# A change to a kernel

A Trainium2 kernel in Tile. Each change is traced through the code before it is run; then its result is given, and at the end why.

## The inputs

From the reference program:

~~~python
D_MODEL = 1024
BATCH = 1
SEQ = 512
DEPTH = 1
N_META = 16
EPS = 1e-6
D_FF = 2816
MLA_HEADS = 8
MLA_Q_RANK = 256
MLA_KV_RANK = 128
MLA_NOPE = 64
MLA_ROPE = 32
MLA_V = 64
ROPE_THETA = 10000.0
Q_BLOCK = 128
GDN_HEADS = 8
GDN_DK = 64
GDN_DV = 64
CONV_K = 4
CHUNK = 64
SPLITS = (MLA_Q_RANK, MLA_KV_RANK, MLA_ROPE,
          GDN_HEADS * GDN_DK, GDN_HEADS * GDN_DK, GDN_HEADS * GDN_DV,
          GDN_HEADS, GDN_HEADS, GDN_HEADS * GDN_DV,
          D_MODEL, D_MODEL)
D_IN = sum(SPLITS)
GDN_CONV_CH = 2 * GDN_HEADS * GDN_DK + GDN_HEADS * GDN_DV
HEAD_DIM = 64
D_MIX = D_MODEL
A_HEADS = D_MIX // 2 // HEAD_DIM
A_KV = A_HEADS // 4
B_HEADS = D_MIX // 2 // HEAD_DIM
B_KV = B_HEADS // 4
D_A = A_HEADS * HEAD_DIM
D_B = B_HEADS * HEAD_DIM
KV_A = A_KV * HEAD_DIM
KV_B = B_KV * HEAD_DIM
N_HEADS_TOTAL = A_HEADS + B_HEADS
SWA_WINDOW = 128
ATTN_BLOCK = 128
CMP_LEN = 32
CMP_STRIDE = 16
CMP_HIDDEN = 256
SEL_LEN = 64
SEL_TOPK = 16
NSA_WINDOW = 512
NSA_Q_CHUNK = 32
def setup_inputs(seed=0):
    out = dict(first_inputs(seed))
    for name, value in second_inputs(seed + 1).items():
        if name != "x":
            out[name + "_2"] = value
    return out
def setup_inputs(seed=0):
    import zlib
    import numpy as np
    out = dict(_drawn_inputs(seed))
    spreads = {}
    factors = {'ffn1_norm': 5.821,
     'mix_norm': 4.563,
     'q_norm': 8.0,
     'kv_norm': 8.0,
     'gdn_norm': 7.908,
     'ffn2_norm': 7.483,
     'final_norm': 2.902,
     'b_ada_2': 8.0,
     'norm_gain_2': 5.818,
     'b_nsa_gate_2': 8.0,
     'q_gain_a_2': 8.0,
     'k_gain_a_2': 8.0,
     'sinks_2': 49.783,
     'q_gain_b_2': 8.0,
     'k_gain_cmp_2': 8.0,
     'k_gain_sel_2': 8.0,
     'k_gain_win_2': 8.0,
     'cmp_pos_k_2': 8.0,
     'cmp_pos_v_2': 3.282,
     'w_cmp_k1_2': 5.766,
     'w_cmp_k2_2': 5.322,
     'rel_bias_2': 4.322}
    for name, (base, spread) in spreads.items():
        noise = np.random.default_rng([zlib.crc32(name.encode()), seed]).standard_normal(out[name].shape)
        drawn = base * np.exp(spread * noise) if base else spread * noise
        out[name] = __import__('jax').numpy.asarray(drawn.astype(out[name].dtype))
    for name, factor in factors.items():
        out[name] = (out[name] * factor).astype(out[name].dtype)
    return out
~~~

## The kernel

This version passes the check below. Parts that the changes do not touch are left out, as marked.

~~~python
import math
from contextlib import ExitStack
from itertools import chain
import numpy as np
import concourse.bass as bass
import concourse.tile as tile
from concourse import mybir
F32 = mybir.dt.float32
F32R = mybir.dt.float32r
U8 = mybir.dt.uint8
AF = mybir.ActivationFunctionType
ALU = mybir.AluOpType
# ... lines 13 to 15 left out
NM = 16
S = 512
NT = S + NM
D = 1024
KD = 8
FF = 2816
KF = FF // 128
HF = KF // 2
EPS = 1e-6
BIG = 1e30
# ... lines 26 to 28 left out
FULL = [(0, 512)]
# ... lines 30 to 36 left out
def _vec(v):
    return np.ascontiguousarray(v.reshape(-1, 128).T)
class Pack:
    def __init__(self):
        self.parts, self.at, self.n = [], {}, 0
    def add(self, name, a):
        a = np.asarray(a, np.float32).reshape(128, -1)
        self.at[name] = (self.n, a.shape[1])
        self.parts.append(a)
        self.n += a.shape[1]
# ... lines 47 to 53 left out
def shape_constants():
# ... lines 55 to 77 left out
    cmp_ = np.zeros((128, 4, 32), np.float32)
# ... lines 79 to 105 left out
def prep(inp):
# ... lines 107 to 118 left out
    seg["ba"] = np.concatenate([seg["b"], seg["a"], np.zeros((D, 48), w.dtype), kr, kr[:, 16:], kr[:, :16]], 1)
    blocks = []
    for n in WIN_ORDER:
        key = n.rstrip("0123456789")
        j = int(n[len(key):] or 0)
        blocks.append(seg[key][:, 128 * j:128 * j + 128].reshape(KD, 128, 128).transpose(1, 0, 2))
    a["win"] = np.ascontiguousarray(np.stack(blocks))
# ... lines 126 to 138 stand in the diff
    seg = {n: w[:, o[i]:o[i + 1]] for i, n in enumerate(names)}
    a["w2t"] = np.ascontiguousarray(np.concatenate([seg[n] for n in ["qa", "ka", "va", "ks", "vs", "qb", "kw", "vw", "gb"]], 1)
# ... lines 141 to 148 stand in the diff
    for n in ("ffn1_norm", "mix_norm", "q_norm", "kv_norm", "ffn2_norm"):
        v.add(n, _vec(f(n)[0]))
    v.add("final_norm", _vec(f("final_norm")))
# ... lines 152 to 158 stand in the diff
        v.add(n, np.concatenate([f(n)[0], f(n)[0]]))
    for n in "kv":
        v.add("pos" + n, f(f"cmp_pos_{n}_2")[0].reshape(16, 2, 64).transpose(1, 2, 0))
# ... lines 162 to 164 left out
    for i, c in enumerate(packs):
# ... lines 166 to 169 left out
def weave(main, side=(), rate=1.0, fill=(), fill_rate=0.0):
    side, due, fdue = iter(side), 0.0, 0.0
    for _ in main:
        due, fdue = due + rate, fdue + fill_rate
        while due >= 1:
            next(side, None)
            due -= 1
        while fdue >= 1:
            next(fill, None)
            fdue -= 1
    for _ in side:
        fdue += fill_rate
        while fdue >= 1:
            next(fill, None)
            fdue -= 1
def body(tc, A, out, VAT, CAT, tap=lambda name, ap: None):
    nc = tc.nc
    V, SC, G, T, SY = nc.vector, nc.scalar, nc.gpsimd, nc.tensor, nc.sync
    es = ExitStack()
    def pool(name, bufs=1, side="left", st=es, **k):
        return st.enter_context(tc.tile_pool(name=name, bufs=bufs, side=side, **k))
    def scope():
        st = ExitStack()
        es.callback(st.close)
        return st
# ... lines 195 to 197 left out
    wp = pool("weights")
    big = pool("big")
    sm = pool("small", 3)
# ... lines 201 to 205 left out
    C = lambda n: col(cst, CAT, n)
    W = lambda n, j=None: col(vec, VAT, n, j)
    ident, ones = C("ident"), C("ones")
    hst = scope()
    hp = pool("h", st=hst)
    hT = hp.tile([128, KD, NT], F32, name="hT")
    SY.dma_start(out=vec, in_=A["vec"])
    turn = {}
    ALL = "01234567"
    def bank(group=ALL):
        i = turn.get(group, 0)
        turn[group] = i + 1
# ... lines 218 to 224 stand in the diff
        def view(t, dims):
            t = t[:, :int(np.prod(dims))]
            return t.rearrange("p (a b) -> p a b", a=dims[0]) if len(dims) == 2 else t
        SY.dma_start(out=view(raw, shape[1:]), in_=src)
        pieces = [(0, shape[1:])]
        if len(shape) == 3 and shape[1] > 1:
            h = (shape[1] + 1) // 2
# ... lines 232 to 242 stand in the diff
                opened.append(split_weights(*feed.pop(0)))
            piece = next(opened[0], None)
            if piece is None:
                opened.pop()
                continue
            hi, lo, raw, w, views = piece
            SC.activation(hi[:, :w], raw, AF.Copy)
# ... lines 250 to 256 stand in the diff
            n = min(step, K - o)
            feed.append((src[:, o:o + n], (128, n, 128)))
    def split_x(hi, lo, src, scale=None):
        if scale is None:
            SC.activation(hi, src, AF.Copy)
            V.tensor_sub(lo, src, hi.bitcast(F32))
        else:
            SC.activation(hi, src, AF.Copy, scale=scale)
            V.scalar_tensor_tensor(lo, src, scale, hi.bitcast(F32), op0=ALU.mult, op1=ALU.subtract)
    def mm3(ps, wh, wl, xh, xl, start, stop):
        T.matmul(ps, lhsT=wh, rhs=xh, start=start, stop=False)
        T.matmul(ps, lhsT=wh, rhs=xl, start=False, stop=False)
        T.matmul(ps, lhsT=wl, rhs=xh, start=False, stop=stop)
    def parts(hi, lo, cols):
        return [(hi[:, :, o:o + w], lo[:, :, o:o + w]) for o, w in cols]
    def mm_steps(banks, K, xs):
        one = len(banks) > 1 and banks[0].tensor is banks[1].tensor
        k = 0
        while k < K:
            wh, wl = next_w()
# ... lines 277 to 286 left out
    def mm_block(*args):
        for _ in mm_steps(*args):
            pass
    def rpow(dst, src):
        G.tensor_tensor(out=dst, in0=src, in1=C("mhalf")[0:src.shape[0], 0:src.shape[1]], op=ALU.pow)
    def token_rsqrt(acc, blocks, nfeat, name, grp=ALL):
# ... lines 293 to 304 left out
    def rows(dst, r, meta, grp=ALL):
        dg = sm.tile([128, 4, 128], F32, tag="diag", name="diag", bufs=1)
        V.tensor_tensor(out=dg, in0=ident.unsqueeze(1).to_broadcast([128, 4, 128]),
                        in1=r[:, 0:4].unsqueeze(2).to_broadcast([128, 4, 128]), op=ALU.mult)
        p = bank(grp)
        T.matmul(p, lhsT=ones, rhs=dg.rearrange("p a b -> p (a b)"), start=True, stop=True)
        o = NM if meta else 0
        SC.activation(dst[:, o:o + S], p, AF.Copy)
        if meta:
            d2 = sm.tile([NM, NM], F32, tag="diag2", name="diag2", bufs=1)
            V.tensor_scalar(d2, ident[:NM, :NM], r[:NM, 4:5], None, op0=ALU.mult)
            p2 = bank(grp)
            T.matmul(p2[:, :NM], lhsT=ones[:NM, :], rhs=d2, start=True, stop=True)
            SC.activation(dst[:, 0:NM], p2[:, :NM], AF.Copy)
    def add_square(acc, src, first, tp):
        if first:
            SC.activation(acc, src, AF.Square)
        else:
# ... lines 323 to 340 stand in the diff
            gh = gp.tile([128, HF, n_tok], F32R, name="gh")
            gl = gp.tile([128, HF, n_tok], F32R, name="gl")
            turn[ALL] = 0
            for hf in range(2):
                late = None
                for m in range(HF):
                    pg = [bank() for _ in halves]
                    mm_block(pg, KD, xs)
                    if late:
                        next(sc, None)
                        late()
                    pu = [bank() for _ in halves]
                    mm_block(pu, KD, xs)
                    def gated(m=m, pg=pg, pu=pu):
                        g = tp.tile([128, n_tok], F32, tag="g", name="g")
                        u = tp.tile([128, n_tok], F32, tag="u", name="u")
                        t = tp.tile([128, n_tok], F32, tag="t", name="t")
                        for b, (o, w) in zip(pg, halves):
                            V.tensor_mul(g[:, o:o + w], b[:, :w], R[:, o:o + w])
                        SC.activation(t, g, AF.Tanh, scale=0.5)
                        for b, (o, w) in zip(pu, halves):
                            V.tensor_mul(u[:, o:o + w], b[:, :w], R[:, o:o + w])
                        V.scalar_tensor_tensor(g, t, 1.0, g, op0=ALU.add, op1=ALU.mult)
                        V.tensor_mul(u, u, g)
                        split_x(gh[:, m], gl[:, m], u)
                    if hf == m == 0:
                        sc, late = scales(), gated
                        next(sc)
                    else:
# ... lines 370 to 383 stand in the diff
    X = [None, None]
    for i in (1, 0):
        xp = pool(f"xg{i}", side="right", st=(xst, xbst)[i])
        X[i] = tuple(xp.tile([128, KD, HALVES[i][1]], F32R, name=f"x{c}{i}") for c in "hl")
# ... lines 388 to 393 stand in the diff
    for k0, n in ((0, 1), (1, 1), (2, 2), (4, 2), (6, 2)):
        SY.dma_start(out=hT[:, k0:k0 + n], in_=A["xT"][:, k0:k0 + n])
        if k0 in (0, 2):
            prefetch(1 + k0 // 2)
        for k in range(k0, k0 + n):
            split_all(k, "ffn1_norm")
    SY.dma_start(out=cst, in_=A["cst0"])
    def scales1():
        for k in range(KD):
            add_square(accq, hT[:, k], k == 0, sm)
# ... lines 404 to 410 stand in the diff
    for m in range(KD):
        split_all(m, "mix_norm")
        SY.dma_start(out=hD[:, m], in_=hT[:, m, NM:])
    tap("h1", hT)
    if tap("stop1", None):
        return es.close()
    hst.close()
    bD = dram.tile([16, 384], F32, name="bD")
    def distances(tp):
        c5 = tp.tile([128, 768], F32, name="c5", bufs=1)
        SY.dma_start(out=c5[:16], in_=A["cst3"][:16, 768:])
        oh = tp.tile([32, 768], F32, name="oh", bufs=1)
        SY.dma_start(out=oh, in_=A["cst3"][:32, 0:768])
        rel = tp.tile([32, 16], F32, name="rel", bufs=1)
        SY.dma_start(out=rel, in_=A["rel"])
# ... lines 426 to 429 left out
            V.tensor_add(c5[:16, a * 384:a * 384 + 384], p[:16, 0:384], c5[:16, a * 384:a * 384 + 384])
            yield
        for a in range(2):
# ... lines 433 to 439 stand in the diff
    for m in range(KD):
        feed_block(A["wo"][m], KD)
    feed_ffn("2")
    gst, mst, s2st, ost = scope(), scope(), scope(), scope()
    kp = pool("mixed", st=gst)
# ... lines 445 to 448 left out
    qh = kp.tile([128, 2, S], F32R, name="qh")
    ql = kp.tile([128, 2, S], F32R, name="ql")
    ch = kp.tile([128, NT], F32R, name="ch")
    cl = kp.tile([128, NT], F32R, name="cl")
# ... lines 453 to 461 left out
    XF = [(X[0][0][:, :, NM:], X[0][1][:, :, NM:]), X[1]]
    HF_ = [(0, 256), (256, 256)]
    def win(name, banks, tp, cin=None, half=None):
# ... lines 465 to 467 left out
        xs = X if every else XF if half is None else [XF[half]]
        if every or half is not None:
            pp = [bank(banks) for _ in xs]
        else:
            p = bank(banks)
            pp = [p[:, o:o + w] for o, w in HF_]
        yield from mm_steps(pp, KD, xs)
        yield True
        def scaled(dst, r=slice(0, 128)):
# ... lines 477 to 488 left out
            t = tp.tile([128, NT], F32, tag="ct", name="ct")
# ... lines 490 to 498 left out
        elif key == "z":
            zr = tp.tile([128, S], F32, tag="gr", name="zr")
            scaled(zr)
            t = tp.tile([128, S], F32, tag="gt", name="zt")
            SC.activation(t, zr, AF.Tanh, scale=0.5)
# ... lines 504 to 509 stand in the diff
            SC.activation(gr, gr, AF.Tanh, scale=0.5)
            SY.dma_start(out=thD[:, j + (8 if key == "gg" else 0), o:o + w], in_=gr)
    N_FIRST = 13
    RATE0, RATE1, RATE2, RATE3 = 0.8, 0.7, 1.5, 2.0
    with ExitStack() as st:
        tp = pool("conv_t", 2, side="right", st=st)
        cins = [tp.tile([128, NT + 3], F32, name=f"cin{i}", bufs=1) for i in range(3)]
# ... lines 517 to 540 left out
    hb = lambda ap, n=64: ap.unsqueeze(2).to_broadcast([ap.shape[0], ap.shape[1], n])
    v3 = lambda ap, n: ap.rearrange("p (a b) -> p a b", a=n)
    bk = {"side": "4567", "tree": ("2", "3")}
    def latent():
        grp = bk["side"]
        aq = sm.tile([128, NT], F32, tag="sq", name="aq", bufs=2)
        SC.activation(aq[:, :S], cq[:, 0], AF.Square)
        aq2 = sm.tile([128, NT], F32, tag="sq", name="aq2", bufs=2)
# ... lines 549 to 552 left out
        akv = sm.tile([128, NT], F32, tag="sq", name="akv", bufs=2)
# ... lines 554 to 579 left out
    SY.dma_start(out=cg, in_=A["cst1"])
# ... lines 581 to 604 left out
        V.tensor_scalar(beta, beta, 0.5, 0.5, op0=ALU.mult, op1=ALU.add)
        V.tensor_tensor(out=sa, in0=pv[:, :, 8:16], in1=bc4(W("dt_bias"), 5), op=ALU.add)
        yield
        SC.activation(e1, sa, AF.Abs)
        SC.activation(e1, e1, AF.Exp, scale=-1.0)
        V.tensor_scalar(e2, e1, 2.0, None, op0=ALU.add)
# ... lines 611 to 618 left out
        V.tensor_scalar(sa, sa, 0.0, None, op0=ALU.max)
        V.scalar_tensor_tensor(sa, se, 2.0, sa, op0=ALU.mult, op1=ALU.add)
# ... lines 621 to 634 left out
        gl = ge[:, 64:96].rearrange("p (b j r) -> p b j r", b=4, r=2)
# ... lines 636 to 640 left out
        V.tensor_scalar(hbeta, beta, 0.5, None, op0=ALU.mult)
# ... lines 642 to 645 left out
    def tl(nm, bufs=1, meta=False):
# ... lines 647 to 661 left out
        sq = tl("sqt")
# ... lines 663 to 692 left out
        todo = [("kT", kn, 2), ("nkT", nkb, 1)]
# ... lines 694 to 700 left out
        for nm, src, bufs in todo:
# ... lines 702 to 709 left out
    def tree_inputs(b, d, qs=(0, 1)):
# ... lines 711 to 753 left out
    def tree(b, d):
# ... lines 755 to 759 left out
        for lv in range(1, levels):
            last = lv == levels - 1
# ... lines 762 to 798 left out
    def scan(b, d):
# ... lines 800 to 836 left out
        sq = tl("sqt")
# ... lines 838 to 852 left out
        V.tensor_tensor(out=v3(ot, 8), in0=v3(ot, 8), in1=hb(rs[:, 0:8]), op=ALU.mult)
        yield
        p = bank(bk["side"])
        for j in range(4):
            T.transpose(p[:, j * 128:j * 128 + 128], ot[:, j * 128:j * 128 + 128], ident)
        V.tensor_tensor(out=og[:, :, b * 128:b * 128 + 128], in0=v3(p, 4), in1=zs[:, :, b * 128:b * 128 + 128], op=ALU.mult)
        yield
    D_ = {b: {} for b in (4, 0, 1, 2, 3)}
    side = chain(rates(), chunk_inputs(4, D_[4]), latent(), tree_inputs(4, D_[4]), tree(4, D_[4]), scan(4, D_[4]), chunk_inputs(0, D_[0]))
# ... lines 862 to 867 stand in the diff
        return es.close()
    bk.update(side="456", tree=("01", "23"))
    with ExitStack() as st:
        pools[True] = pool("gdn_b", 1, side="right", st=st)
        fill = gates(1, pools[True], "7")
        weave(tree_inputs(0, D_[0], (0,)), tree_inputs(0, D_[0], (1,)), 1.0, fill, RATE1)
        for b in range(4):
            side = [scan(b - 1, D_[b - 1])] if b else []
# ... lines 876 to 879 left out
        for _ in fill:
# ... lines 881 to 887 left out
    QB, SB, TB, OB = "01", "234", "56", "7"
# ... lines 889 to 893 left out
    SY.dma_start(out=causal, in_=A["cst2"][:, NT:])
    NK = 4
    Kh = [tq.tile([128, NT], F32R, name=f"Kh{i}", bufs=1) for i in range(NK)]
    Kl = [tq.tile([128, NT], F32R, name=f"Kl{i}", bufs=1) for i in range(NK)]
    split_x(Kh[0][64:128], Kl[0][64:128], krope[64:128])
    for i in range(1, NK):
        for t in (Kh, Kl):
            G.tensor_scalar(t[i][64:128], t[0][64:128].bitcast(F32), 1.0, 0.0, op0=ALU.mult, op1=ALU.add)
    wvh, wvl = next_w()
    for j, (o, n) in enumerate(XB + [MB]):
# ... lines 904 to 919 stand in the diff
        split_x(*Q[h], q)
# ... lines 921 to 927 stand in the diff
    def scores(hp, d):
        d["pn"] = []
        for h in (2 * hp, 2 * hp + 1):
            i3 = h % NK
            Qh, Ql = Q.pop(h)
            pn = mp.tile([128, 4, NT], F32, tag="pn", name="pn", bufs=4)
            d["pn"].append(pn)
            for i in (3, 2, 1, 0):
                nk = NM + 128 * (i + 1)
                parts = [(0, nk)] if nk <= 512 else [(0, 264), (264, 264)]
# ... lines 938 to 945 left out
                last = len(parts) - 1
# ... lines 947 to 953 left out
    def outputs(hp, d):
# ... lines 955 to 958 left out
        for par in range(2):
            pm = bank(TB)
# ... lines 961 to 1003 left out
    for hp in range(1, 4):
# ... lines 1005 to 1022 left out
    wst.close()
    tap("om", om)
    if tap("stop4", None):
        return es.close()
    x2st, h2st = scope(), scope()
    x2p = pool("xg2", side="right", st=x2st)
    xh = x2p.tile([128, KD, S], F32R, name="xh2")
# ... lines 1030 to 1035 stand in the diff
        mh, ml = tp.tile([128, KD, S], F32R, name="mh"), tp.tile([128, KD, S], F32R, name="ml")
        for j in range(4):
            split_x(omh[:, j], oml[:, j], om[:, j])
        for m in range(KD):
            ta = tp.tile([128, S], F32, tag="ta", name="ta", bufs=2)
            SY.dma_start(out=ta, in_=thD[:, m])
# ... lines 1042 to 1056 left out
    XS = [(128 * i, 128) for i in range(4)]
    def scales2():
        r = token_rsqrt(accq, XS, D, "r3", "6")
        yield
        rows(R, r, False, "7")
    tap("h2", h2)
    if tap("stop5", None):
# ... lines 1064 to 1098 stand in the diff
    tok(1536, 280)
    for i in range(2, 4):
        feed_block(A["w2f"][i], KD)
# ... lines 1102 to 1155 stand in the diff
        yield
        rows(accq, ssv[:, 4:8], False, "7")
        yield
        for m in range(KD):
            V.scalar_tensor_tensor(h2[:, m], h2[:, m], W("final_norm", m), accx, op0=ALU.mult, op1=ALU.mult)
            SY.dma_start(out=xD[:, m], in_=h2[:, m])
# ... lines 1162 to 1165 left out
    qan = bp.tile([128, 4, 512], F32, name="qan")
# ... lines 1167 to 1170 left out
    for t in VC:
        G.memset(t, 0.0)
    qga = bp.tile([128, 2], F32, name="qga")
    V.tensor_scalar(qga[:, 0:1], W("q_gain_a_2", 0), -0.125, None, op0=ALU.mult)
    V.tensor_scalar(qga[:, 1:2], W("q_gain_b_2", 0), -0.125, None, op0=ALU.mult)
    nsink = bp.tile([128, 8], F32, name="nsink")
    V.tensor_scalar(nsink, W("sinks_2"), -1.0, None, op0=ALU.mult)
# ... lines 1178 to 1188 stand in the diff
                    T.matmul(pp[tb][:, :n], lhsT=xl[:, k, t], rhs=wh[:, 0], start=False, stop=k == 7)
                yield
        def head_norm(ps, n):
            sq = tp.tile([128, 512], F32, tag="hsq", name="hsq")
            r = tp.tile([128, 16], F32, tag="hr", name="hr", bufs=4)
            o = 0
            for p in ps:
                w = p.shape[1]
                SC.activation(sq[:, o:o + w], p, AF.Square)
                o += w
            V.reduce_sum(r[:, 0:n], v3(sq[:, :o], n), axis=AX.X)
            V.tensor_scalar(r[:, 0:n], r[:, 0:n], 1.0 / 64, EPS, op0=ALU.mult, op1=ALU.add)
            rpow(r[:, 8:8 + n], r[:, 0:n])
            return r[:, 8:8 + n]
# ... lines 1203 to 1228 left out
        def post_kw(pp):
# ... lines 1230 to 1235 left out
            SC.activation(GB, GB, AF.Tanh, scale=0.5)
# ... lines 1237 to 1239 left out
            yield from keys(pp, 0, rr, kw)
            p = bank(TG)
            T.matmul(p[:, 0:96], lhsT=C("flip"), rhs=GB.rearrange("p a b -> p (a b)"), start=True, stop=True)
# ... lines 1243 to 1253 stand in the diff
            yield from mm_steps([p], KD, [(xh, xl)])
            kt = tp.tile([128, S], F32, tag="kt", name="kt")
            SC.activation(kt, p, AF.Copy)
            k2 = tp.tile([128, 2, S], F32, tag="kc2", name="kc2")
            G.memset(k2[64:128, :, S - 1:S], 0.0)
            for g in range(2):
                SY.dma_start(out=k2[0:64, g], in_=kt[64 * g:64 * g + 64])
                SY.dma_start(out=k2[64:128, g, 0:S - 1], in_=kt[64 * g:64 * g + 64, 1:S])
            w2 = tp.tile([128, 2, 64], F32, tag="wc2", name="wc2")
            SY.dma_start(out=w2, in_=A["wc2" + "kv"[i]])
            cmp_.append((k2, w2))
        def flat_c(i):
# ... lines 1266 to 1268 left out
            for g in range(2):
                src = cmp_[i][0][:, g].rearrange("p (n c s) -> p c n s", n=32, c=8, s=2)[:, :, :, 0]
                for u in range(2):
                    V.tensor_tensor(out=fl[:, 8 * u:8 * u + 8, g, 0:31], in0=src[:, :, u:u + 31],
                                    in1=hb(pos[:, 8 * u:8 * u + 8], 31), op=ALU.add)
                yield
            fh = tp.tile([128, 1024], F32R, tag="fh", name="fh")
            fo = tp.tile([128, 1024], F32R, tag="fo", name="fo")
# ... lines 1277 to 1309 stand in the diff
                        V.tensor_copy(VC[g][32 * j:32 * j + 32, j], p[32 * g:32 * g + 32, :64])
                yield
                return
            sq = tp.tile([64, 64], F32, tag="csq", name="csq")
            r = tp.tile([64, 4], F32, tag="cr", name="cr")
            SC.activation(sq, p[:64, :64], AF.Square, accum_out=r[:, 0:1])
            V.tensor_scalar(r[:, 1:2], r[:, 0:1], 1.0 / 64, EPS, op0=ALU.mult, op1=ALU.add)
            rpow(r[:, 2:3], r[:, 1:2])
            yield
            kd = tp.tile([64, 2, 64], F32, tag="kd", name="kd")
            for a in range(2):
                V.tensor_scalar(kd[:, a], p[:64, :64], r[:, 2:3], None, op0=ALU.mult)
            yield
            p = bank(TG)
            T.transpose(p[:, 0:64], kd.rearrange("p a b -> p (a b)"), ident[:64, :64])
            for g in range(2):
                split_x(KSh[g][:, 0:32], KSl[g][:, 0:32], p[:, 32 * g:32 * g + 32], W("k_gain_cmp_2", 0))
            yield
        def gate_z(i, grp):
            p = bank(grp)
            yield from mm_steps([p], KD, [(xh, xl)])
# ... lines 1331 to 1353 stand in the diff
    tap("qan", qan); tap("qbn", qbn); tap("zz", zz); tap("GB", GB)
    tap("ks0", KSh[0].bitcast(F32)); tap("ks1", KSh[1].bitcast(F32)); tap("vc0", VC[0]); tap("vc1", VC[1])
    if tap("stop8", None):
        return es.close()
    yst = scope()
    yp = pool("y", st=yst)
# ... lines 1360 to 1365 left out
    with ExitStack() as st:
        tp = pool("at_t", 1, st=st)
# ... lines 1368 to 1382 left out
        def queries_a(hp):
            p = queries(qan, hp)
            qh = tp.tile([128, S], F32R, tag="qs", name="qh", bufs=4)
            ql = tp.tile([128, S], F32R, tag="qs", name="ql", bufs=4)
            split_x(qh, ql, p, qga[:, 0:1])
            shared[hp] = qh, ql
        def queries_b(hp):
            p = queries(qbn, hp)
            qs = []
            for par in range(2):
                q = tp.tile([128, S], F32R, tag="qs", name="qs", bufs=4)
                hi, lo = rs[par], rs[1 - par]
# ... lines 1395 to 1398 left out
        def scores_a(hp, d):
# ... lines 1400 to 1406 left out
            qh, ql = shared[hp]
            for par in range(2):
# ... lines 1409 to 1416 left out
                for i in (3, 2, 1, 0):
# ... lines 1418 to 1420 left out
                    qs = slice(i * 128, i * 128 + 128)
                    p = bank(SG)
                    mm3(p[:, c0:256], qh[rs[par], qs], ql[rs[par], qs], KAh[g][rs[par], k0:k1], KAl[g][rs[par], k0:k1], True, True)
                    V.tensor_tensor_reduce(out=pn[:, i, c0:256], in0=p[:, c0:256], in1=ba_[par][:, c0:256], op0=ALU.add, op1=ALU.min,
                                           scale=1.0, scalar=nsink[:, h:h + 1], accum_out=mx[:, i:i + 1])
# ... lines 1426 to 1451 left out
        bias = [tp.tile([128, 512], F32, name=f"bias{i}") for i in range(4)]
# ... lines 1453 to 1579 left out
    feeds, A = {}, {}
# ... lines 1581 to 1583 left out
        A[name] = nc.dram_tensor(key, a.shape, mybir.dt.from_np(a.dtype), kind="ExternalInput").ap()
# ... lines 1585 to 1589 left out
~~~

## The check

Each version is built for the chip and then run in the instruction-level simulator with its race detector on. The run must end, and the outputs must be finite and agree with the reference within bounds. A version can fail by a data race, a semaphore race, a deadlock, NaN or inf, wrong values, a read of memory that it has not written, or a refusal by the build. The simulator fills memory that was never written with NaN and refuses most reads of bytes that still belong to an earlier tile. Tile gives a tile its slot at its first write; tiles of one tag take their slots in the order in which the code first writes them, while other ready work may be reordered; a deadlock over slots is found when the kernel is built. The race detector takes semaphore waits and drains, with what follows from them, as order. Queue order serves between TensorE's matmuls and transposes, except in the row-tile case below; on another engine it does not order a compute instruction's write after an earlier compute instruction's read, whatever the distance. It also counts as data races, when nothing orders them, two engines on one PSUM bank and 32-partition quadrant, reads included; two matmuls from different row tiles of one tiling mode into one bank and quadrant; and two Pool instructions in which different Q7 cores both read or both write the same 16 partitions, the cores being counted from each operand's start partition. A wait on an engine's compute instruction covers its earlier compute instructions. Most reads of SBUF or PSUM bytes last written under another tensor's name are refused, padding included.

## Change 1, to the kernel above

~~~diff
--- before.py
+++ after.py
@@ -126,13 +126,16 @@
     wq = f("w_uq")[0].reshape(256, 8, 96)
     wq = np.concatenate([wq, wq[:, :, 80:], wq[:, :, 64:80]], 2).reshape(2, 128, 1024)
     wk = f("w_ukv")[0].reshape(128, 8, 128)
-    a["wml"] = np.ascontiguousarray(np.stack([np.concatenate([wq[0, :, 256 * p:256 * p + 256], wq[1, :, 256 * p:256 * p + 256],
-                                                              wk[:, 2 * p, :64], wk[:, 2 * p + 1, :64]], 1) for p in range(4)]))
+    a["wml"] = np.ascontiguousarray(np.stack([np.stack([wq[0, :, 256 * p:256 * p + 128], wq[1, :, 256 * p:256 * p + 128],
+                                                        wk[:, 2 * p:2 * p + 2, :64].reshape(128, 128),
+                                                        wq[0, :, 256 * p + 128:256 * p + 256], wq[1, :, 256 * p + 128:256 * p + 256]], 1)
+                                              for p in range(4)]))
     a["wmv"] = np.ascontiguousarray(wk[:, :, 64:].reshape(128, 512))
     a["wmo"] = _cols(f("w_mla_o")[0], KD)
     a["wgo"] = _cols(f("w_gdn_o")[0], KD)
     a["wo"] = _cols(f("w_out")[0], KD)
-    a["wada"] = np.ascontiguousarray(f("w_ada_2")[0].reshape(KD, 128, 3072))
+    a["wada"] = np.ascontiguousarray(f("w_ada_2")[0].T.reshape(24, 128, D))
+    a["crow"] = np.ascontiguousarray(np.broadcast_to(f("c_2")[0][None], (128, D)))
     w = f("w_in_2")[0]
     o = np.cumsum([0, 512, 128, 128, 512, 512, 128, 128, 128, 128, 128, 128, 512, 24])
     names = ["qa", "ka", "va", "za", "qb", "kc", "vc", "ks", "vs", "kw", "vw", "zb", "gb"]
@@ -141,8 +144,8 @@
                                     .reshape(KD, 128, 512 * 3 + 280))
     a["w2f"] = _cols(np.concatenate([seg[n] for n in ["kc", "vc", "za", "zb"]], 1), 10)
     a["wo2"] = _cols(f("w_out_2")[0], KD)
+    a["wc1"] = np.ascontiguousarray(np.concatenate([f(f"w_cmp_{n}1_2")[0].reshape(16, 128, 256) for n in "kv"], 2).transpose(1, 0, 2))
     for n in "kv":
-        a["wc1" + n] = np.ascontiguousarray(f(f"w_cmp_{n}1_2")[0].reshape(16, 128, 256).transpose(1, 0, 2))
         a["wc2" + n] = np.ascontiguousarray(f(f"w_cmp_{n}2_2")[0].reshape(2, 128, 64).transpose(1, 0, 2))
     a["rel"] = np.ascontiguousarray(f("rel_bias_2"))
     v = Pack()
@@ -152,7 +155,6 @@
     v.add("conv", f("conv_w")[0].T.reshape(12, 128, 4).transpose(1, 0, 2))
     for n in ("a_log", "dt_bias", "sinks_2", "b_nsa_gate_2"):
         v.add(n, np.broadcast_to(f(n)[0][None], (128, f(n).shape[1])))
-    v.add("c", _vec(f("c_2")[0]))
     v.add("bada", _vec(f("b_ada_2")[0]))
     v.add("ng2", _vec(f("norm_gain_2")[0]))
     for n in ("gdn_norm", "q_gain_a_2", "k_gain_a_2", "q_gain_b_2", "k_gain_cmp_2", "k_gain_sel_2", "k_gain_win_2"):
@@ -218,7 +220,7 @@
         b = group[i % len(group)]
         return psum.tile([128, 512], F32, tag="b" + b, name="b" + b)
     feed, fed = [], []
-    HW = 640
+    HW = 512
     def split_weights(src, shape):
         n = int(np.prod(shape[1:]))
         raw = wp.tile([128, 1024], F32, tag="wraw", name="wraw", bufs=RAWS)
@@ -232,11 +234,16 @@
             pieces = [(0, (h, shape[2])), (h * shape[2], (shape[1] - h, shape[2]))]
         for o, dims in pieces:
             n = int(np.prod(dims))
-            hi = wp.tile([128, HW], F32R, tag="whi", name="whi", bufs=HALF)
-            lo = wp.tile([128, HW], F32R, tag="wlo", name="wlo", bufs=HALF)
+            made[0] += 1
+            more = extra[0] is not None and made[0] % (HALF + 1) == 0
+            hi, lo = [extra[0].tile([128, HW], F32R, tag=t + "x", name=t + "x", bufs=1) if more else
+                      wp.tile([128, HW], F32R, tag=t, name=t, bufs=HALF) for t in ("whi", "wlo")]
             yield hi, lo, raw[:, o:o + n], n, [view(t, dims) for t in (hi, lo)]
-    RAWS, HALF, AHEAD = 3, 3, 2
+    RAWS, HALF, AHEAD = 3, 4, 3
     opened = []
+    extra, made = [None], [0]
+    def close_extra():
+        extra[0] = None
     def prefetch(n):
         while len(fed) < n and (feed or opened):
             if not opened:
@@ -250,7 +257,7 @@
             V.tensor_sub(lo[:, :w], raw, hi[:, :w].bitcast(F32))
             fed.append(views)
     def next_w():
-        prefetch(AHEAD + 1)
+        prefetch(AHEAD + 1 + (extra[0] is not None))
         return fed.pop(0)
     def feed_block(src, K, step=8):
         for o in range(0, K, step):
@@ -323,18 +330,20 @@
             q = tp.tile([128, src.shape[1]], F32, tag="sq", name="sq", bufs=2)
             SC.activation(q, src, AF.Square)
             V.tensor_add(acc, acc, q)
+    N_ENDS = 3
+    ENDS = [(0, 256), (256, 256)]
     def feed_ffn(n):
         for hf in range(2):
             for m in range(HF):
                 for q in range(2):
                     feed_block(A["wgu" + n][hf * HF + m, q], KD, 8 if feed else 4)
-            for m in range(KD):
-                feed_block(A["wdn" + n][m, :, hf * HF:(hf + 1) * HF], HF)
+            for m in list(range(KD)) + (list(range(KD - N_ENDS, KD)) if n == "2" and hf == 1 else []):
+                feed_block(A["wdn" + n][m, :, hf * HF:(hf + 1) * HF], HF, 6)
     feed_ffn("1")
     GATES = [f"g{c}{i}" for c in "mg" for i in range(8)]
     for name in WIN_ORDER + GATES:
         feed_block(A["win"][WIN_ORDER.index(name)], KD)
-    def ffn(h, n_tok, halves, xs, scales, done, step=None):
+    def ffn(h, n_tok, halves, xs, scales, done, step=None, ends=()):
         with ExitStack() as st:
             gp = pool("ffn_g", st=st)
             tp = pool("ffn_t", 2, st=st)
@@ -370,14 +379,17 @@
                         late = gated()
                     if step:
                         step()
-                for m in range(KD):
-                    pd = [bank() for _ in halves]
-                    mm_block(pd, HF, parts(gh, gl, halves))
-                    for b, (o, w) in zip(pd, halves):
+                todo = [(m, halves) for m in range(KD)]
+                if hf == 1 and ends:
+                    todo = todo[:-N_ENDS] + [(m, [e]) for e in ends for m in range(KD - N_ENDS, KD)]
+                for m, cols in todo:
+                    pd = [bank() for _ in cols]
+                    mm_block(pd, HF, parts(gh, gl, cols))
+                    for b, (o, w) in zip(pd, cols):
                         hs = h[:, m, o:o + w]
                         V.scalar_tensor_tensor(hs, b[:, :w], 0.25, hs, op0=ALU.mult, op1=ALU.add)
                     if hf == 1:
-                        done(m, tp)
+                        done(m, tp, cols[0][0], sum(w for _, w in cols))
     R = big.tile([128, NT], F32, name="R")
     accq = big.tile([128, NT], F32, name="accq")
     xbst, xst = scope(), scope()
@@ -388,6 +400,8 @@
     def split_all(k, name):
         for (hi, lo), (o, w) in zip(X, HALVES):
             split_x(hi[:, k], lo[:, k], hT[:, k, o:o + w], W(name, k))
+    wxst = scope()
+    extra[0] = pool("weights_x1", side="right", st=wxst)
     warm = sm.tile([128, 8], F32, tag="tv", name="warm")
     V.memset(warm, 0.0)
     SC.activation(warm, warm, AF.Tanh)
@@ -404,7 +418,7 @@
         r = token_rsqrt(accq, XB + [MB], D, "r1", "6")
         yield
         rows(R, r, True, "7")
-    def next1(m, tp):
+    def next1(m, tp, o, w):
         add_square(accq, hT[:, m], m == 0, tp)
     ffn(hT, NT, HALVES, X, scales1, next1)
     hD = dram.tile([128, KD, S], F32, name="hD")
@@ -433,7 +447,7 @@
             SY.dma_start(out=bD[8 * a:8 * a + 8], in_=c5[8 * a:8 * a + 8, a * 384:a * 384 + 384])
     feed.append((A["wmv"], (128, 512)))
     for hp in range(4):
-        feed.append((A["wml"][hp], (128, 640)))
+        feed.append((A["wml"][hp], (128, 5, 128)))
     for w in ("wgo", "wmo"):
         for m in range(KD):
             feed_block(A[w][m], 4)
@@ -504,6 +518,8 @@
             V.scalar_tensor_tensor(zs[:, j], t, 1.0, zr, op0=ALU.add, op1=ALU.mult)
             G.tensor_scalar(zs[:, j], zs[:, j], W("gdn_norm", 0), 0.5, op0=ALU.mult, op1=ALU.mult)
         else:
+            if name == "gg6" and half == 0:
+                close_extra()
             o, w = HF_[half]
             gr = tp.tile([128, w], F32, tag="ga", name="gr", bufs=3)
             V.tensor_mul(gr, pp[0][:, :w], R[:, NM + o:NM + o + w])
@@ -862,6 +878,7 @@
     gates = lambda half, tp, banks: chain(*[win(n, banks, tp, None, half) for n in GATES])
     weave(chain(*[win(n, "01", gtp) for n in WIN_ORDER[N_FIRST:-16]], gates(0, gtp, "01")), side, RATE0)
     ost.close()
+    wxst.close()
     xst.close()
     tap("s2", s2); tap("krope", krope[64:128]); tap("ba", ba); tap("zs", zs)
     if tap("stop2", None):
@@ -904,16 +921,13 @@
         p = bank(ALL)
         mm3(p[:n], ch[:, o:o + n], cl[:, o:o + n], wvh, wvl, True, True)
         (V.tensor_copy if j % 2 else SC.copy)(Vt[:n, j], p[:n])
-    wm, Q = [None], {}
+    Q = {}
     def project(h):
         par = h % 2
-        if par == 0:
-            wm[0] = next_w()
-        wh, wl = wm[0]
+        wh, wl = next_w()
         p = bank(QB)
         for k in range(2):
-            c = slice(256 * k + 128 * par, 256 * k + 128 * par + 128)
-            mm3(p, wh[:, c], wl[:, c], qh[:, k], ql[:, k], k == 0, k == 1)
+            mm3(p, wh[:, k], wl[:, k], qh[:, k], ql[:, k], k == 0, k == 1)
         q = tq.tile([128, S], F32, tag="q", name="q")
         V.scalar_tensor_tensor(q, p, -(96.0 ** -0.5), tabk[:, NM:], op0=ALU.mult, op1=ALU.mult)
         Q[h] = tq.tile([128, S], F32R, tag="Qh", name="Qh"), tq.tile([128, S], F32R, tag="Ql", name="Ql")
@@ -921,7 +935,7 @@
         if par == 0:
             for o, w in [(0, 264), (264, 264)]:
                 p = bank(QB)
-                mm3(p[:, :w], wh[:, 512:640], wl[:, 512:640], ch[:, o:o + w], cl[:, o:o + w], True, True)
+                mm3(p[:, :w], wh[:, 2], wl[:, 2], ch[:, o:o + w], cl[:, o:o + w], True, True)
                 for a in range(2):
                     i = (h + a) % NK
                     split_x(Kh[i][0:64, o:o + w], Kl[i][0:64, o:o + w], p[64 * a:64 * a + 64, :w])
@@ -1030,6 +1044,7 @@
     xl = x2p.tile([128, KD, S], F32R, name="xl2")
     h2p = pool("h2", side="right", st=h2st)
     h2 = h2p.tile([128, KD, S], F32, name="h2")
+    extra[0] = pool("weights_x2", side="right", st=h2st)
     with ExitStack() as st:
         tp = pool("merge", 1, st=st)
         omh, oml = tp.tile([128, 4, S], F32R, name="omh"), tp.tile([128, 4, S], F32R, name="oml")
@@ -1064,35 +1079,42 @@
         return es.close()
     ast = scope()
     apl = pool("ada", side="right", st=ast)
-    madd = apl.tile([128, 3, 1024], F32, name="madd")
-    csil = apl.tile([128, 8], F32, name="csil")
-    SC.activation(csil, W("c"), AF.Tanh, scale=0.5)
+    mdp = pool("mod")
+    mod = mdp.tile([128, 24], F32, name="mod")
+    csil = apl.tile([128, D], F32, name="csil")
+    ct = apl.tile([128, D], F32, tag="wada", name="ct", bufs=3)
+    SY.dma_start(out=ct, in_=A["crow"])
+    SC.activation(csil, ct, AF.Tanh, scale=0.5)
     V.tensor_scalar(csil, csil, 0.5, 0.5, op0=ALU.mult, op1=ALU.add)
-    V.tensor_mul(csil, csil, W("c"))
-    ada_todo = [(k, q) for k in range(KD) for q in range(3)]
+    V.tensor_mul(csil, csil, ct)
+    ada_todo = list(range(24))
     def ada_step():
         if not ada_todo:
             return
-        k, q = ada_todo.pop(0)
-        raw = apl.tile([128, 1024], F32, tag="wada", name="wada", bufs=2)
-        SY.dma_start(out=raw, in_=A["wada"][k, :, q * 1024:(q + 1) * 1024])
-        if k == 0:
-            V.tensor_scalar(madd[:, q], raw, csil[:, 0:1], None, op0=ALU.mult)
-        else:
-            V.scalar_tensor_tensor(madd[:, q], raw, csil[:, k:k + 1], madd[:, q], op0=ALU.mult, op1=ALU.add)
-    mdp = pool("mod")
+        q = ada_todo.pop(0)
+        raw = apl.tile([128, D], F32, tag="wada", name="wada", bufs=3)
+        SY.dma_start(out=raw, in_=A["wada"][q])
+        V.tensor_tensor_reduce(out=raw, in0=raw, in1=csil, op0=ALU.mult, op1=ALU.add, scale=1.0, scalar=0.0,
+                               accum_out=mod[:, q:q + 1])
     accx = accq[:, :S]
     accf = mdp.tile([128, S], F32, name="accf")
-    def next2(m, tp):
-        add_square(accx, h2[:, m], m == 0, tp)
-        q = tp.tile([128, S], F32, tag="sq", name="sqf", bufs=2)
-        SC.activation(q, h2[:, m], AF.Square, scale=W("final_norm", m))
+    def next2(m, tp, o, w):
+        c = slice(o, o + w)
+        add_square(accx[:, c], h2[:, m, c], m == 0, tp)
+        q = tp.tile([128, S], F32, tag="sq", name="sqf", bufs=2)[:, :w]
+        SC.activation(q, h2[:, m, c], AF.Square, scale=W("final_norm", m))
         if m == 0:
             V.tensor_copy(accf, q)
         else:
-            V.tensor_add(accf, accf, q)
+            V.tensor_add(accf[:, c], accf[:, c], q)
+        if o and m < KD - 1:
+            next(halves2[0])
+        if m == KD - 1 and not o:
+            halves2.append(stats(0))
+            halves2.append(stats(1))
     tok = lambda c0, n: [feed.append((A["w2t"][2 * k:2 * k + 2, :, c0:c0 + n].rearrange("k p c -> p k c"), (128, 2, n)))
                          for k in range(4)]
+    tok(512, 512)
     tok(512, 512)
     for i in range(2):
         feed_block(A["w2f"][i], KD)
@@ -1102,54 +1124,70 @@
     tok(0, 512)
     for i in range(4):
         feed_block(A["w2f"][4 + i], KD)
-        for c in range(2):
-            c4 = 8 * (i % 2) + 4 * c
-            feed.append((A["wc1" + "kv"[i // 2]][:, c4:c4 + 4], (128, 4, 256)))
+        for c in range(4 * i, 4 * i + 4, 2):
+            feed.append((A["wc1"][:, c:c + 2], (128, 2, 512)))
     tok(1024, 512)
     for i in range(8, 10):
         feed_block(A["w2f"][i], KD)
     for m in range(KD):
         feed_block(A["wo2"][m], KD)
-    mod = mdp.tile([128, 24], F32, name="mod")
     g2 = mdp.tile([128, 8], F32, name="g2")
     hgate = mdp.tile([128, 8], F32, name="hgate")
-    def modulation(qs, p):
-        for q in qs:
-            T.matmul(p[:, q:q + 1], lhsT=madd[:, q // 8, (q % 8) * 128:(q % 8) * 128 + 128], rhs=ones[:, 0:1], start=True, stop=True)
     steps = []
     def step2():
         steps.append(1)
-        ada_step()
-        if len(steps) > 3:
+        if len(steps) > 2:
             ada_step()
-    ffn(h2, S, FULL, [(xh, xl)], scales2, next2, step2)
+            ada_step()
+        if len(steps) == HF:
+            modulated()
+    ssv = mdp.tile([128, 8], F32, name="ssv")
+    rf = mdp.tile([128, 8], F32, name="rf")
+    halves2 = []
+    def modulated():
+        V.tensor_add(mod, mod, W("bada"))
+        V.scalar_tensor_tensor(g2, mod[:, 8:16], 1.0, W("ng2"), op0=ALU.add, op1=ALU.mult)
+        V.tensor_mul(g2, g2, W("final_norm"))
+        V.tensor_scalar(hgate, mod[:, 16:24], 0.5, None, op0=ALU.mult)
+    def stats(e):
+        o, w = ENDS[e]
+        c = slice(o, o + w)
+        j0, j1 = slice(2 * e, 2 * e + 2), slice(4 + 2 * e, 6 + 2 * e)
+        p = bank("6")
+        for j in (2 * e, 2 * e + 1):
+            t = slice(128 * j, 128 * j + 128)
+            T.matmul(p[:, j:j + 1], lhsT=accx[:, t], rhs=ones[:, 0:1], start=True, stop=True)
+            T.matmul(p[:, 4 + j:5 + j], lhsT=accf[:, t], rhs=ones[:, 0:1], start=True, stop=True)
+        V.tensor_scalar(ssv[:, j0], p[:, j0], 1.0 / D, EPS, op0=ALU.mult, op1=ALU.add)
+        V.tensor_scalar(ssv[:, j1], p[:, j1], 1.0 / D, None, op0=ALU.mult)
+        V.scalar_tensor_tensor(ssv[:, j1], ssv[:, j0], EPS, ssv[:, j1], op0=ALU.mult, op1=ALU.add)
+        rpow(rf[:, j0], ssv[:, j1])
+        dg = sm.tile([128, 4, 128], F32, tag="diag", name="diag", bufs=1)[:, 0:2]
+        V.tensor_tensor(out=dg, in0=ident.unsqueeze(1).to_broadcast([128, 2, 128]),
+                        in1=rf[:, j0].unsqueeze(2).to_broadcast([128, 2, 128]), op=ALU.mult)
+        yield
+        p = bank("7")
+        T.matmul(p[:, :w], lhsT=ones, rhs=dg.rearrange("p a b -> p (a b)"), start=True, stop=True)
+        SC.activation(R[:, c], p[:, :w], AF.Copy)
+        yield
+        for m in range(KD):
+            a = sm.tile([128, NT], F32, tag="sq", name="hm", bufs=2)[:, :w]
+            if m % 2:
+                G.tensor_scalar(a, h2[:, m, c], g2[:, m:m + 1], 1.0, op0=ALU.mult, op1=ALU.mult)
+                G.tensor_tensor(out=a, in0=a, in1=R[:, c], op=ALU.mult)
+            else:
+                V.scalar_tensor_tensor(a, h2[:, m, c], g2[:, m:m + 1], p[:, :w], op0=ALU.mult, op1=ALU.mult)
+            SC.activation(xh[:, m, c], a, AF.Identity, bias=mod[:, m:m + 1])
+            V.scalar_tensor_tensor(xl[:, m, c], a, mod[:, m:m + 1], xh[:, m, c].bitcast(F32), op0=ALU.add, op1=ALU.subtract)
+            if m % 2:
+                yield
+    ffn(h2, S, FULL, [(xh, xl)], scales2, next2, step2, ENDS)
     tap("h3", h2)
     if tap("stop6", None):
         return es.close()
+    weave(halves2[0])
     bp = pool("b2")
-    pm, p = bank("5"), bank("6")
-    modulation(range(14), pm)
-    for j, (o, n) in enumerate(XS):
-        T.matmul(p[:, j:j + 1], lhsT=accx[:, o:o + n], rhs=ones[:, 0:1], start=True, stop=True)
-        T.matmul(p[:, 4 + j:5 + j], lhsT=accf[:, o:o + n], rhs=ones[:, 0:1], start=True, stop=True)
-    modulation(range(14, 24), pm)
-    ssv = bp.tile([128, 8], F32, name="ssv")
-    rf = bp.tile([128, 8], F32, name="rf")
-    V.tensor_scalar(ssv[:, 0:4], p[:, 0:4], 1.0 / D, EPS, op0=ALU.mult, op1=ALU.add)
-    V.tensor_scalar(ssv[:, 4:8], p[:, 4:8], 1.0 / D, None, op0=ALU.mult)
-    V.scalar_tensor_tensor(ssv[:, 4:8], ssv[:, 0:4], EPS, ssv[:, 4:8], op0=ALU.mult, op1=ALU.add)
-    rpow(rf[:, 4:8], ssv[:, 4:8])
-    V.tensor_add(mod, pm[:, 0:24], W("bada"))
-    V.scalar_tensor_tensor(g2, mod[:, 8:16], 1.0, W("ng2"), op0=ALU.add, op1=ALU.mult)
-    V.tensor_mul(g2, g2, W("final_norm"))
-    rows(R, rf[:, 4:8], False, "7")
-    V.tensor_scalar(hgate, mod[:, 16:24], 0.5, None, op0=ALU.mult)
     ast.close()
-    for m in range(KD):
-        a = sm.tile([128, NT], F32, tag="sq", name="hm", bufs=2)[:, :S]
-        V.scalar_tensor_tensor(a, h2[:, m], g2[:, m:m + 1], R[:, :S], op0=ALU.mult, op1=ALU.mult)
-        SC.activation(xh[:, m], a, AF.Identity, bias=mod[:, m:m + 1])
-        V.scalar_tensor_tensor(xl[:, m], a, mod[:, m:m + 1], xh[:, m].bitcast(F32), op0=ALU.add, op1=ALU.subtract)
     xD = dram.tile([128, KD, S], F32, name="xD")
     def residual():
         rpow(ssv[:, 4:8], ssv[:, 0:4])
@@ -1178,11 +1216,12 @@
     TG = "67"
     with ExitStack() as st:
         tp = pool("pr_t", 2, st=st)
-        def tok_group(n, pp, grp):
-            pp += [bank(grp) for _ in range(4)]
+        def tok_group(n, pp, grp, tbs=range(4)):
+            if not pp:
+                pp += [bank(grp) for _ in range(4)]
             for k in range(KD):
                 wh, wl = next_w()
-                for tb in range(4):
+                for tb in tbs:
                     t = slice(tb * 128, tb * 128 + 128)
                     T.matmul(pp[tb][:, :n], lhsT=xh[:, k, t], rhs=wh[:, 0], start=k == 0, stop=False)
                     T.matmul(pp[tb][:, :n], lhsT=xh[:, k, t], rhs=wl[:, 0], start=False, stop=False)
@@ -1243,11 +1282,14 @@
             V.tensor_copy(GB, v3(p[:, 0:96], 4))
             yield from keys_t(kw, KWh, KWl, 0, W("k_gain_win_2", 0))
         def post_q(pp, dst):
-            for tb in range(4):
-                r = head_norm([pp[tb]], 8)
-                yield
-                V.tensor_tensor(out=v3(dst[:, tb], 8), in0=v3(pp[tb], 8), in1=hb(r), op=ALU.mult)
-                yield
+            r = []
+            for tb in range(5):
+                if tb < 4:
+                    r.append(head_norm([pp[tb]], 8))
+                    yield
+                if tb:
+                    V.tensor_tensor(out=v3(dst[:, tb - 1], 8), in0=v3(pp[tb - 1], 8), in1=hb(r[tb - 1]), op=ALU.mult)
+                    yield
         cmp_ = []
         def raw_c(i):
             p = bank("45")
@@ -1277,33 +1319,34 @@
             split_x(fh, fo, fl.rearrange("p a b c -> p (a b c)"))
             cmp_[i] += (fh, fo)
             yield
-        def first_c(i):
+        def first_c(hd):
             p = bank("4")
-            fh, fo = cmp_[i][2:]
-            for c2 in range(8):
+            for c in range(16):
                 wh, wl = next_w()
-                for c in range(2):
-                    cc = 2 * c2 + c
-                    ls = slice(cc * 64, cc * 64 + 64)
-                    T.matmul(p[:64, :256], lhsT=fh[:, ls], rhs=wh[:, c], start=cc == 0, stop=False)
-                    T.matmul(p[:64, :256], lhsT=fh[:, ls], rhs=wl[:, c], start=False, stop=False)
-                    T.matmul(p[:64, :256], lhsT=fo[:, ls], rhs=wh[:, c], start=False, stop=cc == 15)
-                yield
-            hd = tp.tile([64, 256], F32, tag="hd", name="hd")
-            SC.activation(hd, p[:64, :256], AF.Tanh, scale=0.5)
-            V.scalar_tensor_tensor(hd, hd, 1.0, p[:64, :256], op0=ALU.add, op1=ALU.mult)
-            cmp_[i] += (hd,)
-        def second_c(i):
-            w2, hd = cmp_[i][1], cmp_[i][4]
+                ls = slice(c * 64, c * 64 + 64)
+                for i in range(2):
+                    cs = slice(256 * i, 256 * i + 256)
+                    for x, w, last in ((2, wh, False), (2, wl, False), (3, wh, c == 15 and i == 1)):
+                        T.matmul(p[:64, cs], lhsT=cmp_[i][x][:, ls], rhs=w[:, 0, cs], start=c == i == 0 and x == 2 and w is wh, stop=last)
+                yield
+            h = tp.tile([64, 512], F32, tag="hd", name="hd", bufs=1)
+            SC.activation(h, p[:64], AF.Tanh, scale=0.5)
+            V.scalar_tensor_tensor(h, h, 1.0, p[:64], op0=ALU.add, op1=ALU.mult)
+            hd.append(h)
+        def second_c(hd):
+            p = bank(TG)
+            for c in range(4):
+                T.transpose(p[:, c * 64:c * 64 + 64], hd[0][:, c * 128:c * 128 + 128], ident[:64, :64])
+            hT_ = tp.tile([128, 256], F32, tag="hdT", name="hdT", bufs=1)
+            SC.activation(hT_, p[:, 0:256], AF.Copy, scale=0.5)
+            yield
+            for i in (1, 0):
+                yield from second_of(i, hT_)
+        def second_of(i, hT_):
+            w2 = cmp_[i][1]
             p = bank(TG)
             for c in range(2):
-                T.transpose(p[:, c * 64:c * 64 + 64], hd[:, c * 128:c * 128 + 128], ident[:64, :64])
-            hT_ = tp.tile([128, 128], F32, tag="hdT", name="hdT")
-            SC.activation(hT_, p[:, 0:128], AF.Copy, scale=0.5)
-            yield
-            p = bank(TG)
-            for c in range(2):
-                T.matmul(p[:64, :64], lhsT=hT_[:, c * 64:c * 64 + 64], rhs=w2[:, c], start=c == 0, stop=c == 1)
+                T.matmul(p[:64, :64], lhsT=hT_[:, (2 * i + c) * 64:(2 * i + c) * 64 + 64], rhs=w2[:, c], start=c == 0, stop=c == 1)
             if i == 1:
                 for g in range(2):
                     for j in range(4):
@@ -1331,23 +1374,25 @@
             t = tp.tile([128, S], F32, tag="kt", name="zt")
             SC.activation(t, p, AF.Tanh, scale=0.5)
             V.scalar_tensor_tensor(zz[:, i], t, 1.0, p, op0=ALU.add, op1=ALU.mult)
-        def mixed():
-            for i in range(2):
-                f = first_c(i)
-                for j in range(2):
-                    yield from gate_z(2 + 2 * i + j, "5")
-                    for _ in range(4):
-                        next(f)
-                        yield
-                next(f, None)
+        def mixed(hd):
+            f = first_c(hd)
+            for j in range(4):
+                yield from gate_z(2 + j, "5")
+                for _ in range(4):
+                    next(f)
+                    yield
+            next(f, None)
         kv, kw, qa, qb = [], [], [], []
-        weave(tok_group(512, kv, "0123"))
+        weave(tok_group(512, kv, "0123", (0, 1)), halves2[1], 1.0)
+        weave(tok_group(512, kv, "0123", (2, 3)))
         weave(chain(raw_c(0), raw_c(1)), post_kv(kv), 2.4)
         weave(tok_group(280, kw, "0123"), chain(flat_c(0), flat_c(1)), 0.7)
         weave(chain(gate_z(0, "45"), gate_z(1, "45")), post_kw(kw), 1.3)
         weave(tok_group(512, qa, "0123"), residual(), 1.1)
-        weave(mixed(), post_q(qa, qan), 0.5)
-        weave(tok_group(512, qb, "0123"), chain(second_c(0), second_c(1)), 0.9)
+        hd = []
+        weave(mixed(hd), post_q(qa, qan), 0.5)
+        weave(tok_group(512, qb, "0123"), second_c(hd), 0.9)
+        close_extra()
         weave(chain(gate_z(6, "45"), gate_z(7, "45")), post_q(qb, qbn), 1.0)
     h2st.close()
     x2st.close()
~~~

### Trace

1. The hunks in order.
- `prep`: `wml` becomes [4][128,5,128], `wada` [24,128,1024], new `crow` [128,1024], joined `wc1` [128,16,512]; `"c"` leaves the pack.
- `split_weights`: `HW` 640 to 512, `HALF` 3 to 4, `AHEAD` 2 to 3; extra tags `whix`/`wlox`, one slot each, in a pool held by `extra[0]`.
- `feed_ffn`/`ffn`: `wdn` in steps of 6, the last three blocks twice for the second FFN; `ends` splits those blocks into column halves; `done` gains `o, w`.
- `wxst`, `close_extra` at `gg6` half 0; `project` takes one piece per head.
- Ada: `mod` [128,24] now filled column by column through `accum_out`; `csil` [128,1024]; tag `wada` with 3 slots.
- `next2`, `stats` (banks 6 and 7), `modulated`, `step2`; `R`, `accf`, `ssv`, `rf`, `g2`, `hgate`, `xh`, `xl`.
- Projections: `tok_group` in two halves, `post_q` staggered, `first_c`/`second_c` joined over k and v.

2. Do the `wml` pieces match their use? The stack holds planes q0 even, q1 even, k, q0 odd, q1 odd. The shape (128,5,128) gives `h = (5 + 1) // 2` = 3, so the pieces are planes 0..2 and 3..4. Head parity 0 reads `wh[:, 0]`, `wh[:, 1]` and `wh[:, 2]`; parity 1 reads planes 0 and 1 of its own piece. Widths are 384 and 256, under 512. The raw width 640 fits 1024. The calls of `project` are left out; taken in head order the pieces agree.

3. Do other pieces exceed 512? Eight planes of 128 split into 4 and 4, each 512. A six-plane `wdn` block splits into 3 and 3, and a five-plane one into 3 and 2. `wmv` is one piece of 512. `(128, 2, 512)` splits into single planes of 512, which `wh[:, 0]` and `w[:, 0, cs]` index. Closed.

4. Can a tile of `weights_x1` be read after `wxst.close()`? Pieces are counted by `made`.
- FFN 1: 44 `wgu` blocks, the first in steps of 4, give 43·2 + 4 = 90. Its 16 `wdn` blocks give 4 pieces each, 64. Total 154.
- `SPLITS` gives 20 non-gate blocks of 128 columns (cq 2, ckv 1, ba 1, q, k, v, z 4 each), plus 16 gates: 72 pieces. Half 0 therefore ends at piece 226.
- After `gg6` the popped count is 224, and `prefetch(AHEAD + 1 + 1)` followed by the pop leaves four ready, so `made` is 228.
- Extra tiles are multiples of 5. The last is 225, used by `gg7`, and 227 and 228 come from the ordinary tags. Then `extra[0] = None`.

The block count rests on `SPLITS`, since `WIN_ORDER` itself is left out; with it the close is safe.

5. Do the repeated down blocks match their feed? The feed holds m = 0..7, then 5, 6, 7. The loop takes `todo[:-N_ENDS]`, m = 0..4 over the full width, then 5, 6, 7 for the first half and 5, 6, 7 for the second. The sequences are equal.

6. Does `stats(0)` hold bank 7 while `ffn` wants it? With `FULL` each `bank()` call takes one ALL turn. Half 0 uses 22 + 8 = 30, and the up part of half 1 brings the count to 52. The down calls take turns 52 to 62. The last three are 60 (b4), 61 (b5) and 62 (b6). `next(halves2[0])` runs after m=5 and m=6 of the second end: the first opens bank 6, the second opens bank 7 after turn 61. Turn 62 takes b6, whose earlier `p` has had its last read in `ssv`. Bank 7 is not asked for until `weave(halves2[0])` has drained the generator. No slot cycle.

7. Do the single-column matmuls in `stats` disturb each other in bank 6? Each has `start=True, stop=True` and accumulates nothing. The Trainium skill's PSUM page says `first_mm` clears bits and not data, so finished columns stay. In `first_c` the only start is at `c == i == 0`, x == 2, `w is wh`; the i = 1 columns find clear bits and overwrite, the form that page allows for disjoint columns. Closed.

8. Is the ada arithmetic right? `w_ada.T.reshape(24,128,D)` puts output channel 128q+p at plane q, partition p. The product with silu(c), summed over 1024 columns, is `mod[p,q]`. `_vec` lays `bada` out alike. Each `ada_step` writes exactly one column: `accum_out=mod[:, q:q + 1]`.

9. When are all 24 columns of `mod` written, and when are they read? `FF // 128` = 22, so `HF` = 11. `if step: step()` stands in the body of `for m in range(HF)`, so `step2` runs 11 times in half 0 and 11 in half 1.
- Calls 1 and 2: `len(steps) > 2` is false, no column.
- Call 3: columns 0 and 1. Call 4: columns 2 and 3.
- Call 7: columns 8 and 9.
- Call 11: columns 16 and 17. Nine calls of two make 18 columns.

In that same call 11, `if len(steps) == HF: modulated()` is true. Columns 18 to 23 would be written by calls 12, 13 and 14.

10. Could anything else have filled columns 18..23 by then? `ada_todo = list(range(24))` is popped only by `ada_step`, which only `step2` calls. The old `modulation` matmuls are gone, and no memset of `mod` appears between its allocation and the `ffn` call, a span printed in full by the diff apart from a few `feed` lines around `tok`. Those omitted lines stand among weight feeds; the column writes are the pops alone. Tile orders a read after writes already traced, not after ones traced later, so reordering cannot supply them.

11. What does the read meet? The first instruction of `modulated` is `V.tensor_add(mod, mod, W("bada"))` over all 24 columns. It reads 24 bytes per partition that no instruction has written under the name `mod`. `mod` is in a left-side pool opened after `merge` has closed, where earlier phases kept their tiles. Bytes last written under another name are refused; if those bytes were untouched, they would hold NaN. Later `ada_step` calls would also overwrite columns 18..23 without `bada`, and `hgate` would stay as computed too early.

12. Remaining places. `g2` uses columns 8..15 and the biases columns 0..7, all complete by call 6, so those are sound. `stats` writes `R` after the last `gated` of half 1, so no gate loses its scale. `tok_group` with `tbs` (0, 1) needs token columns 0..255, ready from `stats(0)`; `stats(1)` is drained by the first weave before blocks 2 and 3. The extra `tok(512, 512)` matches the second pass. `second_c` transposes chunks 0..3, and `second_of` picks `2 * i + c` with the factor 0.5 kept in `hT_`.

13. Weighing. One fault stands, present on every schedule: `modulated()` at call 11 reads six columns of `mod` whose writers come at calls 12 to 14. The forecast is a refused read of unwritten or foreign bytes at that `tensor_add`.

Verdict before the run: it reads memory that it has not written, or goes out of bounds (chance of passing: 3 in 100).

### Result

The version read memory that it had not written, or went out of bounds.

~~~text
RuntimeError: Attempt to read data for sbuf tensor mod_11057 (id: 1348) accessed memory that's potentially conflicting with
  - zs_4631 (line 459, 
~~~

## Trying a fix

Steps 9 to 11 found this fault. The refused tensor, `mod_11057` (id 1348), is the `mod` that `modulated()` reads whole at call `HF`; `zs_4631`, with its line 459, is the earlier owner of the bytes. The message is cut after that line. The call has to move to call 14, `HF + 3`.

~~~diff
--- before.py
+++ after.py
@@ -1140,5 +1140,5 @@
             ada_step()
             ada_step()
-        if len(steps) == HF:
+        if len(steps) == HF + 3:
             modulated()
     ssv = mdp.tile([128, 8], F32, name="ssv")
~~~

Calls 3 to 14 write two columns each, which makes all 24 before `modulated()` runs in call 14. `step2` is called 22 times, so the call is reached, still before the down blocks and `stats(0)` need `g2`, and no later write touches `mod`. No space or bank is added. The risk left is a second fault in the split `stats`, the extra weight pools or the joined compression, all of which run after the old stopping point or rest on left-out lines. Chance of passing: 85 in 100.

The patched version passed the check.

The pass confirms that `modulated()` came too early and that the rest meets this check; the patched version was not run on a chip. The patch cures the fault and gives up nothing of the change. The cause says "has to move to call 14", but any call from 14 to 22 comes after the last column and before `stats(0)`. A test that `ada_todo` has run empty would also serve if it lets `modulated()` run only once; at calls 15 to 22 it would hold again, and each repeat would add `bada` to `mod` once more. The try also says that the down blocks need `g2`: they do not read it, and those of half 0 run before call 12. In the printed lines only `stats` reads `g2` after it is set.

## Why change 1 failed

The deciding rule is in the check: most reads of bytes last written under another tensor's name are refused. Tile can order a read only after writers already traced. Before the change, `mod` was first written whole, by `V.tensor_add(mod, pm[:, 0:24], W("bada"))` after `ffn` and all the `modulation` matmuls.

A chip would be harmed too (not run), by the code: `hgate` is computed from `mod[:, 16:24]`, so six of its eight columns would come from stale bytes, and the true sums arrive only after `hgate` is set.

The trace in hindsight. The forecast was right. Step 9 decided it with the call count, and step 11 placed the refusal.

Step 12 has false words: "`g2` uses columns 8..15 and the biases columns 0..7, all complete by call 6". Call 6 completes columns 0 to 7 only; columns 8 to 15 are complete at call 10, still before call 11, so the conclusion about `g2` holds.

Step 2 rested on the left-out calls of `project`, step 4 on the left-out `WIN_ORDER`, as each says. The result settles step 11's alternative: the bytes were refused as another tile's. The patched version keeps every other line of the change, so its pass bears out the piece layout of step 2 and the close of step 4 as far as the check sees them, though no run tested either alone.

To carry over. When a result is filled piece by piece from a stepped callback and finished at a fixed call count, work out which call writes the last piece, start-up skips included, and compare it with the call that reads the whole.
